# A change to a kernel

A Trainium2 kernel in raw Bass. Each change is traced through the code before it is run; then its result is given, and at the end why.

## The inputs

From the reference program:

~~~python
D_MODEL = 1024
BATCH = 1
SEQ = 256
DEPTH = 2
N_A_LAYERS = DEPTH // 2
N_B_LAYERS = DEPTH - N_A_LAYERS
N_DENSE = (DEPTH + 1) // 2
N_MOE = DEPTH // 2
SSM_WIDTH = D_MODEL
SSM_GROUP = 16
SSM_GROUPS = SSM_WIDTH // SSM_GROUP
SSM_STATE = 64
SSM_CHUNK = 128
DT_MIN = 1e-3
DT_MAX = 1e-1
N_HEADS = 8
QK_NOPE_DIM = 128
QK_ROPE_DIM = 64
V_HEAD_DIM = 128
QK_HEAD_DIM = QK_NOPE_DIM + QK_ROPE_DIM
Q_LORA_RANK = 384
KV_LORA_RANK = 256
ROPE_THETA = 10000.0
Q_BLOCK = 128
SOFTMAX_SCALE = QK_HEAD_DIM ** -0.5
D_FF = 2816
N_EXPERTS = 8
TOP_K = 2
EXPERT_FF = 3584
MOE_BLOCK = 128
NORM_EPS = 1e-6
kernel_name = 'hybrid_s5_mla_moe_yoco'
~~~

The reference program's inputs, by name, type and shape:

~~~text
x: float32 [1, 256, 1024]
c: float32 [1, 1024]
positions: int32 [1, 256]
ada_w: float32 [2, 1024, 6144]
ada_b: float32 [2, 6144]
norm_mix_pre: float32 [2, 1024]
norm_mix_post: float32 [2, 1024]
norm_ffn_pre: float32 [2, 1024]
norm_ffn_post: float32 [2, 1024]
ssm_w_in: float32 [1, 1024, 1024]
ssm_log_step: float32 [1, 64]
ssm_a_re: float32 [1, 64, 64]
ssm_a_im: float32 [1, 64, 64]
ssm_b_re: float32 [1, 64, 64, 16]
ssm_b_im: float32 [1, 64, 64, 16]
ssm_c_re: float32 [1, 64, 16, 64]
ssm_c_im: float32 [1, 64, 16, 64]
ssm_d: float32 [1, 1024]
ssm_w_out: float32 [1, 1024, 2048]
kv_ada_w: float32 [1024, 2048]
kv_ada_b: float32 [2048]
kv_norm: float32 [1024]
mla_w_dkv: float32 [1024, 320]
mla_kv_norm: float32 [256]
mla_w_ukv: float32 [256, 2048]
mla_w_dq: float32 [1, 1024, 384]
mla_q_norm: float32 [1, 384]
mla_w_uq: float32 [1, 384, 1536]
mla_w_o: float32 [1, 1024, 1024]
ffn_w_gu: float32 [1, 1024, 5632]
ffn_w_down: float32 [1, 2816, 1024]
moe_router: float32 [1, 1024, 8]
moe_w_gu: float32 [1, 8, 1024, 7168]
moe_w_down: float32 [1, 8, 3584, 1024]
~~~

## The kernel

This version passes the check below. Parts that the changes do not touch are left out, as marked.

~~~python
import concourse.bass as bass
from concourse import mybir
from contextlib import ExitStack
import numpy as np
FP32 = mybir.dt.float32
FP32R = mybir.dt.float32r
I32 = mybir.dt.int32
U32 = mybir.dt.uint32
ALU = mybir.AluOpType
ACT = mybir.ActivationFunctionType
AX = mybir.AxisListType
P = 128
D = 1024
T = 256
TB = T // P
KD = D // P
BANK = 512
WCOLS = 4096
# ... lines 19 to 25 left out
HEADS, NOPE, ROPE, VD = 8, 128, 64, 128
QLORA, KVLORA = 384, 256
SCALE = float((NOPE + ROPE) ** -0.5)
HALF = ROPE // 2
# ... lines 30 to 32 left out
FG = 256
# ... lines 34 to 44 left out
C_ID, C_MASK, C_TRI, C_ONES, C_IOTA, C_FREQ = 0, 128, 256, 384, 512, 640
# ... lines 46 to 48 left out
V_KVNORM, V_KVLORA, V_QNORM, V_SSMD, V_ADAB, V_C = 64, 72, 74, 77, 85, 197
V_STEP, V_ARE, V_AIM = 205, 237, 269
V_N = 301
A_SHM, A_SCM, A_GM, A_SHF, A_SCF, A_GF, A_KV = 0, 8, 16, 24, 32, 40, 96
# ... lines 53 to 80 left out
def tile_list():
    tiles = [("ada", i, WCOLS) for i in range(4)]
    tiles += [("w_in", i, WCOLS) for i in range(2)]
    tiles += [("ada", i, WCOLS) for i in range(4, ADA_TILES)]
    tiles += [("w_out", i, WCOLS) for i in range(4)]
    tiles += [("ffn_" + kind, g, WCOLS // (1 + (kind == "dn" and 2 * g + 2 > F_GROUPS)))
              for kind, g in tile_order(F_GROUPS)]
# ... lines 88 to 95 stand in the diff
    ctx = ExitStack()
    sems = {}
    def S(name):
        if name not in sems:
            sems[name] = ctx.enter_context(nc.semaphore(name))
        return sems[name]
    at_byte = {}
    def sb(name, cols, dt=FP32, rows=P):
        at_byte[name] = -(-nc.sbuf_base // 32) * 32
        return ctx.enter_context(nc.sbuf_tensor(name, [rows, cols], dt))
    TILES = tile_list()
    N0 = len(TILES)
    AT = {(w, i): n for n, (w, i, _) in enumerate(TILES)}
    SUMMED = [AT["ada", t] for t in DVE_ADA]
    def tile_done(n):
        if n in SUMMED:
            return S("ada_summed"), SUMMED.index(n) + 1
        return S("tile_used"), n + 1 - sum(m < n for m in SUMMED)
    with ctx:
        ring = sb("ring", SLOTS * WCOLS)
        cons = sb("cons", C_N)
        vec = sb("vec", V_N)
        x = sb("x", TB * D)
        xn = sb("xn", TB * D)
        hT = sb("hT", KD * T)
        hsT = sb("hsT", KD * T)
# ... lines 122 to 131 left out
        rope = sb("rope", 2 * TB * HALF)
# ... lines 133 to 135 left out
        work = sb("work", WORK)
# ... lines 137 to 140 left out
        s_hi, s_lo = rounded("s_hi", "xn", 0, KD * T), rounded("s_lo", "hsT", 0, KD * T)
        psum = ctx.enter_context(nc.psum_tensor("psum", [P, 8 * BANK], FP32))
        ident = cons[:, C_ID:C_ID + P]
        ones = cons[:, C_ONES:C_ONES + P]
        iota = cons[:, C_IOTA:C_IOTA + P]
        def bank(b, o=0, n=BANK, p0=0, p1=P):
            return psum[p0:p1, b * BANK + o:b * BANK + o + n]
# ... lines 148 to 157 left out
        def cols(ap, o, n=1):
            return ap[:, o:o + n]
        m = Area()
        b_re, b_im, c_re, c_im = (m.take(1024) for _ in range(4))
# ... lines 162 to 167 left out
        tabs = [(m.take(512), m.take(512)) for _ in range(2)]
        turns, mag, cf_re, cf_im = (m.take(PAIRS) for _ in range(4))
# ... lines 170 to 174 left out
        rot = [cols(xn, 0, 1024), cols(xn, 1024, 1024), cols(hsT, 0, 1024)]
        cn_re = cols(hsT, 1024, 1024)
        bb = [cols(hsT, 0, 1024), cols(hsT, 1024, 1024)]
# ... lines 178 to 185 left out
        ckv = m.take(TB * (KVLORA + 2 * ROPE))
        cq = m.take(TB * QLORA)
        ckvT = m.take(2 * T)
        krT = m.take(T)
        cqT = m.take(3 * T)
        kT = m.take(HEADS * T)
        vv = m.take(TB * HEADS * VD)
        qT = m.take(HEADS * T)
        qr = m.take(TB * HEADS * ROPE)
# ... lines 195 to 199 left out
        oT = hsT
# ... lines 201 to 208 left out
        ye_hi, ye_lo = rounded("ye_hi", "hsT", 0, D), rounded("ye_lo", "hsT", D, D)
        xeT = cols(hsT, 0, D)
        acc = hT
# ... lines 212 to 214 left out
        oh1, oh2, msel, gsel, posn = (m.take(TB * 8) for _ in range(5))
        gg = m.take(3 * TB)
        cnt, over, incl, rank, ones8 = (m.take(8) for _ in range(5))
# ... lines 218 to 225 left out
        def tile_wait(eng, n):
            eng.wait_ge(S(f"tile_loaded{n % SLOTS}"), 16 * (n // SLOTS + 1))
        def tile(n, o=0, w=WCOLS):
            return ring[:, (n % SLOTS) * WCOLS + o:(n % SLOTS) * WCOLS + o + w]
        NORMS = {"mix0": 0, "mix0p": 4, "ffn0": 8, "ffn0p": 12, "mix1": 16, "kvl": 20, "ql": 24,
                 "mix1p": 28, "ffn1": 32, "ffn1p": 36}
# ... lines 232 to 238 stand in the diff
        def _(sp):
            sp.dma_start(vec[:, :], a["vec"]).then_inc(S("vec_loaded"), 16)
            sp.dma_start(cons[:, :], a["cons"]).then_inc(S("cons_loaded"), 16)
            sp.dma_start(x[:, :].rearrange("p (b d) -> p b d", b=TB),
                         a["x"].rearrange("(b p) d -> p b d", p=P)).then_inc(S("x_loaded"), 16)
            for n, (w, i, c) in enumerate(TILES):
# ... lines 245 to 247 left out
                if n == AT["w_in", 1]:
# ... lines 249 to 251 left out
            def expert_tiles(j, e):
                for t in range(E_TILES):
                    kind, g = tile_order(E_GROUPS)[t]
                    n = N0 + t
                    sp.wait_ge(S("tile_used"), tile_done(n - SLOTS)[1] + E_TILES * j)
                    src = a["e_gu"][e, g, :, :] if kind == "gu" else a["e_dn"][e, g, :, :]
                    sp.dma_start(tile(n), src).then_inc(S(f"tile_loaded{n % SLOTS}"), 16)
# ... lines 259 to 262 left out
            with sp.Fori(EXPERTS, ITEMS) as j:
# ... lines 264 to 266 left out
                with sp.Else():
                    sp.nop()
# ... lines 269 to 273 left out
        def _(act):
# ... lines 275 to 278 left out
            def squares(tag, src, junk, wait, n, src1=None):
                k = NORMS[tag]
                act.activation(cols(tab_junk, k // 4), cols(ones, 0), ACT.Sqrt)
                act.wait_ge(S(wait) if isinstance(wait, str) else wait, n)
                act.activation(junk, src, ACT.Square, accum_out=cols(stat, k)).then_inc(S("squares"), 1)
                if src1 is not None:
                    act.activation(cols(hsT, D, D), src1, ACT.Square, accum_out=cols(stat, k + 1)
                                   ).then_inc(S("squares"), 1)
                root(tag)
            def normed(tag):
                k = NORMS[tag] + 2
                act.wait_ge(S("rstd"), k // 4 + 1)
                act.activation(cols(xn, D, D), cols(x, D, D), ACT.Copy, scale=cols(stat, k + 1)
                               ).then_inc(S("normed_act"), 1)
            def modulate(turned, scale, shift, dst):
                for k in ACT_SLICES:
                    act.wait_ge(S("turned"), 4 * TURNED.index(turned) + k // 2 + 1)
                    act.activation(cols(dst, k * T, T), bank(k // 2, (k % 2) * T, T), ACT.Identity,
                                   scale=cols(mcol, scale + k), bias=cols(adaC, shift + k)
                                   ).then_inc(S("mod_act"), 1)
            def ada_row(i, t):
                act.wait_ge(*tile_done(AT["ada", t]))
                if i >= 1:
                    act.wait_ge(S("ada_turned"), i)
                act.activation(rowbuf[0:1, :], bank(6 + i % 2, 0, BANK, 0, 1), ACT.Copy).then_inc(S("ada_row"), 1)
            act.wait_ge(S("vec_loaded"), 16)
            act.activation(cact[:, :], cols(vec, V_C, KD), ACT.Silu).then_inc(S("cact"), 1)
            act.wait_ge(S("cons_loaded"), 16)
            squares("mix0", cols(x, 0, D), cols(xn, 0, D), "x_loaded", 16)
            normed("mix0")
            act.wait_ge(S("theta"), 1)
            act.activation(q[4], q[3], ACT.Sin).then_inc(S("theta_sin"), 1)
            act.activation(q[5], q[3], ACT.Sin, scale=0.5).then_inc(S("theta_sin"), 1)
# ... lines 312 to 314 left out
            modulate("mix0", 0, A_SHM, hT)
            act.wait_ge(S("rope_turns"), 1)
            act.activation(cols(rope, 64, 64), rp[0], ACT.Sin, scale=TWO_PI).then_inc(S("rope_tab"), 1)
            act.activation(cols(rope, 0, 64), rp[1], ACT.Sin, scale=TWO_PI).then_inc(S("rope_tab"), 1)
            def tables(k):
# ... lines 320 to 326 left out
                act.activation(sin, ph_a, ACT.Sin, scale=TWO_PI).then_inc(S("table"), 1)
                act.activation(ph_b, ph_a, ACT.Abs).then_inc(S("phase_abs"), 1)
                act.wait_ge(S("phase_abs"), k + 1)
                act.activation(cos, ph_b, ACT.Sin, scale=-TWO_PI, bias=half_pi).then_inc(S("table"), 1)
            tables(0)
            act.wait_ge(S("blocks_loaded"), 16)
            act.activation(c_im, c_im, ACT.Copy, scale=-1.0).then_inc(S("c_negated"), 1)
            act.wait_ge(*tile_done(AT["w_in", 1]))
            for k in ACT_SLICES:
                act.activation(cols(hT, k * T, T), bank(k // 2, (k % 2) * T, T), ACT.Copy).then_inc(S("u_act"), 1)
            act.wait_ge(S("bb_turned"), 4)
            act.activation(bbT[1], psum[:, 6 * BANK:8 * BANK], ACT.Copy).then_inc(S("bbT_im"), 1)
            act.activation(cn_re, c_re, ACT.Copy, scale=-1.0).then_inc(S("c_negated"), 1)
# ... lines 340 to 346 left out
            for k in range(KD):
                act.wait_ge(S("y_skip"), k + 1)
                act.activation(cols(hT, k * T, T), cols(hT, k * T, T), ACT.Gelu_apprx_tanh
# ... lines 350 to 352 left out
                for k_ in range(KD - 1) if k == KD - 2 else [k] if k == KD - 1 else []:
                    act.wait_ge(S("y_gelu"), k_ + 1)
                    act.activation(s_hi[:, k_ * T:(k_ + 1) * T], cols(hT, k_ * T, T), ACT.Copy
                                   ).then_inc(S("s_hi"), 1)
            def split(q0, n, o, quarters, j=0, first=0):
                for i in range(first, quarters):
# ... lines 359 to 363 left out
                    act.activation(w_hi[qn % 4][:, :], tile(n, i * QUARTER, QUARTER), ACT.Copy
                                   ).then_inc(S("w_hi"), 1)
            split(Q_OUT, AT["w_out", 0], 0, 4)
            for i in range(4):
                if i < 3:
                    split(Q_OUT + 4 * (i + 1), AT["w_out", i + 1], 0, 4)
# ... lines 370 to 383 left out
            split(Q_FFN, AT["ffn_gu", 0], 0, 4)
            squares("ffn0", cols(x, 0, D), cols(hsT, 0, D), "residual_pool", 1)
            normed("ffn0")
            act.wait_ge(S("gates"), 2)
            act.activation(cols(zz, 0, D), psum[:, 4 * BANK:6 * BANK], ACT.Copy).then_inc(S("gate_row"), 1)
            modulate("ffn0", 8, A_SHF, hT)
            for k in range(KD):
# ... lines 391 to 395 left out
                act.activation(s_hi[:, k * T:(k + 1) * T], cols(hT, k * T, T), ACT.Copy).then_inc(S("s_hi"), 1)
            def swiglu(tag, blocks_, groups, h_hi, sg, n0, q0, j):
# ... lines 398 to 407 left out
                def silu(g):
                    act.wait_ge(S("quarter_used"), used("gu", g))
                    for b in range(blocks_):
                        if blocks_ == 2:
                            if g >= 1:
                                act.wait_ge(S(tag + "_h"), 2 * g - 1 + b)
                            src, dst = bank(2 * (g % 2) + b, 0, FG), cols(sg, b * FG, FG)
                        else:
                            if g >= 2:
                                act.wait_ge(S(tag + "_h"), g - 1 + j * groups)
                            src, dst = bank(g % 2, 0, FG), cols(sg, (g % 2) * FG, FG)
                        act.activation(dst, src, ACT.Silu).then_inc(S(tag + "_silu"), 1)
                def turned(g):
# ... lines 421 to 423 left out
                    act.activation(h_hi[:, (g % 2) * 2 * wide:(g % 2 + 1) * 2 * wide],
                                   bank(TURN_BANK[blocks_][g % 2], 0, 2 * wide),
                                   ACT.Copy).then_inc(S(tag + "_hi"), 1)
# ... lines 427 to 446 left out
                    if g + 2 == groups and blocks_ == 1:
                        item_tokens(j + 1)
            swiglu("f", TB, F_GROUPS, f_hi, f_sg, AT["ffn_gu", 0], Q_FFN, 0)
            squares("ffn0p", psum[:, 4 * BANK:6 * BANK], cols(hsT, 0, D), "quarter_used", Q_EXP,
# ... lines 451 to 475 stand in the diff
                for h in range(n):
                    sc = cols(sc_, (s % 2) * BANK + h * nk, nk)
                    i = STEP_AT[s] + h
# ... lines 479 to 484 stand in the diff
                act.wait_ge(S("p_turned"), s + 1)
                if s >= 2:
                    act.wait_ge(S("o"), s - 1)
                act.activation(cols(probT, (s % 2) * BANK, BANK), bank(2 + s % 2), ACT.Copy).then_inc(S("pT"), 1)
            squares("mix1p", psum[:, 4 * BANK:6 * BANK], cols(hsT, 0, D), *tile_done(AT["wo", 1]),
                    psum[:, 6 * BANK:8 * BANK])
            squares("ffn1", cols(x, 0, D), cols(xn, 0, D), "residual_pool", 3)
            normed("ffn1")
            modulate("ffn1", 32, 48 + A_SHF, hT)
            act.wait_ge(S("top_gap"), 1)
            act.activation(cols(gg, 0, TB), cols(gg, 0, TB), ACT.Exp).then_inc(S("gap_exp"), 1)
            def item_tokens(j):
                act.wait_ge(S("dispatched"), 2 * j + 1)
                for k in range(KD // 2):
                    act.activation(cols(xeT, k * P, P), psum[:, 6 * BANK + k * P:6 * BANK + (k + 1) * P],
                                   ACT.Identity, scale=cols(mcol, 32 + k), bias=cols(adaC, 48 + A_SHF + k)
                                   ).then_inc(S("xe_act"), 1)
                act.wait_ge(S("xe_act"), 4 * j + 4)
                act.activation(xe_hi[:, 0:BANK], cols(xeT, 0, BANK), ACT.Copy).then_inc(S("xe_hi"), 1)
                act.wait_ge(S("xe_dve"), 4 * j + 4)
                act.activation(xe_hi[:, BANK:D], cols(xeT, BANK, BANK), ACT.Copy).then_inc(S("xe_hi"), 1)
            def gated_result(j):
# ... lines 507 to 509 left out
                act.activation(ye_hi[:, 0:BANK], bank(4), ACT.Copy, scale=gate_s).then_inc(S("ye_hi"), 1)
# ... lines 511 to 513 left out
            with act.Fori(0, ITEMS) as j:
# ... lines 515 to 517 left out
                with act.Else():
                    act.nop()
            gated_result(n_items)
            squares("ffn1p", cols(acc, 0, D), cols(hsT, 0, D), "experts_done", 1)
        @block.gpsimd
        def _(pool):
# ... lines 524 to 547 left out
                for dst, tab, g in products[2:] if k == KD - 1 else products:
                    pool.tensor_tensor(four(dst), wide(tab, shape), four(g), ALU.mult
                                       ).then_inc(S("rotated"), 1)
            for i in range(3):
                pool.wait_ge(S("scaled"), i + 1)
# ... lines 553 to 558 stand in the diff
                for c in range(2):
                    pool.wait_ge(S("xe_hi"), 2 * j + c + 1)
                    pool.tensor_tensor(xe_lo[:, c * BANK:(c + 1) * BANK], cols(xeT, c * BANK, BANK),
                                       xe_hi[:, c * BANK:(c + 1) * BANK], ALU.subtract).then_inc(S("xe_lo"), 1)
            item_tokens(0)
            with pool.Fori(0, ITEMS) as j:
                with pool.If(j < n_items):
                    item_tokens(j + 1)
                with pool.Else():
                    pool.nop()
        @block.vector
        def _(dve):
            chained = [0]
            def link(ins):
                chained[0] += 1
                ins.then_inc(S("dve_chain"), 1)
                dve.wait_ge(S("dve_chain"), chained[0])
            def mean_root(tag, width, src=None, junk=None, meanwhile=lambda: None):
                k = NORMS[tag]
                if src is not None:
                    link(dve.scalar_tensor_tensor(junk, src, 1.0, src, ALU.mult, ALU.mult,
                                                  accum_out=cols(stat, k + 1)))
                if tag in SQUARED:
                    dve.wait_ge(S("squares"), SQUARED[tag])
                dve.tensor_scalar(cols(stat, k + 2, 2), cols(stat, k, 2), 1.0 / width, EPS, ALU.mult, ALU.add
# ... lines 584 to 588 left out
            def normed(tag):
                mean_root(tag, D, cols(x, D, D), cols(xn, D, D))
                dve.tensor_scalar(cols(xn, 0, D), cols(x, 0, D), cols(stat, NORMS[tag] + 2), None, ALU.mult
                                  ).then_inc(S("normed"), 1)
            def latent_normed(tag, src, width, step):
                mean_root(tag, width, cols(src, step, width), cols(xn, 512, width))
                for b in range(TB):
                    dve.tensor_scalar(cols(src, b * step, width), cols(src, b * step, width),
                                      cols(stat, NORMS[tag] + 2 + b), None, ALU.mult).then_inc(S("normed"), 1)
            def modulate(turned, scale, shift, dst):
                for k in DVE_SLICES:
                    dve.wait_ge(S("turned"), 4 * TURNED.index(turned) + k // 2 + 1)
                    dve.tensor_scalar(cols(dst, k * T, T), bank(k // 2, (k % 2) * T, T), cols(mcol, scale + k),
                                      cols(adaC, shift + k), ALU.mult, ALU.add).then_inc(S("mod_dve"), 1)
            def ada_cols(t, n, rows, sums_):
                dve.wait_ge(S("ada_turned"), rows)
                dve.wait_ge(S("sum_turned"), sums_)
                link(dve.tensor_tensor(cols(adaC, 4 * t, 4 * (n - t)), bank(5, t * 4, 4 * (n - t)),
                                       cols(vec, V_ADAB + 4 * t, 4 * (n - t)), ALU.add))
            def gains(dst, scale, gain):
                return dve.scalar_tensor_tensor(cols(mcol, dst, KD), cols(adaC, scale, KD), 1.0, cols(vec, gain, KD),
                                                ALU.add, ALU.mult)
            def residual(tag, src, gate, dst):
                k = NORMS[tag] + 2
                for b in range(TB):
                    ins = dve.scalar_tensor_tensor(cols(dst, b * D, D), src[b], cols(stat, k + b), gate,
# ... lines 615 to 620 left out
            def whole_turns(dst, src, scale):
                link(dve.tensor_scalar(dst, src, scale, MAGIC, ALU.mult, ALU.add))
# ... lines 623 to 627 left out
            def cos_phase(dst, turn):
                link(dve.tensor_scalar(dst, turn, 0.25, None, ALU.is_gt))
                return dve.scalar_tensor_tensor(dst, turn, 0.25, dst, ALU.add, ALU.subtract)
            def exact_exp(src, t1, t2, power, rq):
                whole_turns(t1, src, 1.4426950408889634)
                link(dve.scalar_tensor_tensor(t2, t1, -LN2_1, src, ALU.mult, ALU.add))
# ... lines 634 to 646 left out
            step, are, aim = (cols(vec, V_STEP + i * PAIRS, PAIRS) for i in range(3))
# ... lines 648 to 656 left out
            normed("mix0")
# ... lines 658 to 676 left out
            def ada_sum(i, t, dst):
                n = AT["ada", t]
                tile_wait(dve, n)
# ... lines 680 to 690 left out
            modulate("mix0", 0, A_SHM, hT)
            dve.wait_ge(S("pos_loaded"), 16)
            link(dve.tensor_copy(rp[3], pos_i[:, :]))
            for b in range(TB):
                link(dve.tensor_scalar(cols(rp[0], b * HALF, HALF), cons[:, C_FREQ:C_FREQ + HALF],
# ... lines 696 to 713 left out
            dve.wait_ge(*tile_done(AT["w_in", 1]))
            for k in DVE_SLICES:
                dve.tensor_copy(cols(hT, k * T, T), bank(k // 2, (k % 2) * T, T)).then_inc(S("u_dve"), 1)
            dve.wait_ge(S("bb_turned"), 2)
            dve.tensor_copy(bbT[0], psum[:, 4 * BANK:6 * BANK]).then_inc(S("bbT_re"), 1)
            dve.wait_ge(S("rope_tab"), 2)
            shape = [P, PAIRS_KT, 2, CHUNK]
            def skip(k):
                dve.wait_ge(S("y_ssm"), k + 1)
                dve.scalar_tensor_tensor(cols(hT, k * T, T), cols(hT, k * T, T), cols(vec, V_SSMD + k),
# ... lines 724 to 727 left out
            for k in range(KD):
                cos, sin = tabs[k % 2]
                v_re, v_im = (psum[:, 0:4 * BANK].rearrange("p (q i c t) -> p q i c t", q=PAIRS_KT, i=2, c=2)[:, :, i]
# ... lines 731 to 760 left out
                    dve.tensor_tensor(dst, last_t[t_], ends[g], ALU.mult).then_inc(S("dve_chain"), 1)
# ... lines 762 to 778 left out
            def split(q0, n, quarters, j=0, first=0, last=True):
# ... lines 780 to 785 left out
                if last:
                    dve.wait_ge(S("w_lo"), q0 + quarters + j * E_QUARTERS)
                    dve.nop().then_inc(S("tile_used"), 1)
            for k in range(KD):
# ... lines 790 to 792 left out
                dve.tensor_tensor(s_lo[:, k * T:(k + 1) * T], cols(hT, k * T, T), s_hi[:, k * T:(k + 1) * T],
                                  ALU.subtract).then_inc(S("s_lo"), 1)
            split(Q_OUT, AT["w_out", 0], 4)
            ada_cols(4, ADA_TILES, ADA_TILES - len(DVE_ADA), len(DVE_ADA))
            for dst, scale, gain in ((8, A_SCF, V_FFNPRE), (16, 48 + A_SCM, V_MIXPRE + 8), (24, A_KV + 8, V_KVNORM),
                                     (32, 48 + A_SCF, V_FFNPRE + 8)):
                gains(dst, scale, gain).then_inc(S("mcols"), 1)
            for i, (g, gain) in enumerate(((A_GM, V_MIXPOST), (A_GF, V_FFNPOST), (48 + A_GM, V_MIXPOST + 8),
                                           (48 + A_GF, V_FFNPOST + 8))):
                dve.tensor_tensor(cols(gcol, i * KD, KD), cols(adaC, g, KD), cols(vec, gain, KD), ALU.mult
                                  ).then_inc(S("mcols"), 1)
            dve.wait_ge(S("mcols"), 8)
            for i in range(4):
                if i < 3:
                    split(Q_OUT + 4 * (i + 1), AT["w_out", i + 1], 4)
# ... lines 808 to 819 left out
            dve.wait_ge(S("gates"), 1)
            residual("mix0p", [cols(zz, b * D, D) for b in range(TB)], psum[:, 6 * BANK:8 * BANK], zz)
            normed("ffn0")
            split(Q_FFN, AT["ffn_gu", 0], 2, last=False)
            modulate("ffn0", 8, A_SHF, hT)
            for k in range(KD):
                dve.wait_ge(S("s_hi"), KD + k + 1)
                dve.tensor_tensor(s_lo[:, k * T:(k + 1) * T], cols(hT, k * T, T), s_hi[:, k * T:(k + 1) * T],
                                  ALU.subtract).then_inc(S("s_lo"), 1)
            split(Q_FFN, AT["ffn_gu", 0], 4, first=2)
# ... lines 830 to 877 left out
                    if g + 2 == groups and blocks_ == 1:
                        item_tokens(j + 1)
            swiglu("f", TB, F_GROUPS, f_h, f_hi, f_lo, f_sg, AT["ffn_gu", 0], Q_FFN, 0)
            y_ = [psum[:, (4 + 2 * b) * BANK:(6 + 2 * b) * BANK] for b in range(TB)]
# ... lines 882 to 889 stand in the diff
                c_, s_ = cols(rope, b * HALF, HALF), cols(rope, 64 + b * HALF, HALF)
                if lead:
                    c_, s_ = (v_.unsqueeze(1).broadcast_to([P, lead, HALF]) for v_ in (c_, s_))
                for dst, u1, u2, f1, f2, op in ((dst1, x1, x2, c_, s_, ALU.subtract), (dst2, x1, x2, s_, c_, ALU.add)):
                    link(dve.tensor_tensor(t1, u1, f1, ALU.mult))
                    link(dve.tensor_tensor(t2, u2, f2, ALU.mult))
                    link(dve.tensor_tensor(dst, t1, t2, op))
# ... lines 897 to 914 stand in the diff
            heads = lambda ap, o: ap.rearrange("p (h d) -> p h d", h=HEADS)[:, :, o:o + HALF]
            rt = [cols(xn, i * 256, 256).rearrange("p (h d) -> p h d", h=HEADS) for i in range(2)]
            for b in range(TB):
                dve.wait_ge(S("qr_"), b + 1)
                dst = cols(qr, b * 512, 512)
                turn(heads(dst, 0), heads(dst, HALF), heads(bank(4 + b), 0), heads(bank(4 + b), HALF), b, HEADS,
                     rt[0], rt[1])
                dve.nop().then_inc(S("qr"), 1)
# ... lines 923 to 963 left out
            dve.wait_ge(S("gate_row"), 2)
            residual("mix1p", y_, cols(xn, D, D), hsT)
            normed("ffn1")
            modulate("ffn1", 32, 48 + A_SHF, hT)
            def item_tokens(j):
                dve.wait_ge(S("dispatched"), 2 * j + 2)
                for k in range(KD // 2, KD):
                    dve.tensor_scalar(cols(xeT, k * P, P), psum[:, 6 * BANK + k * P:6 * BANK + (k + 1) * P],
                                      cols(mcol, 32 + k), cols(adaC, 48 + A_SHF + k), ALU.mult, ALU.add
                                      ).then_inc(S("xe_dve"), 1)
            def item_places(j):
                for b in range(TB):
                    col = b * (ITEMS + 1) + j
                    col = slice(col, col + 1) if isinstance(j, int) else bass.ds(col, 1)
                    dve.tensor_scalar(cols(pm, b * P, P), iota, posj[:, col], None, ALU.is_equal
# ... lines 979 to 985 stand in the diff
            iota8 = cols(iota, 0, 8)
            iota8b = iota8.unsqueeze(1).broadcast_to([P, TB, 8])
            for b in range(TB):
                link(dve.max(cols(mx, b * 8, 8), cols(lg, b * 8, 8)))
# ... lines 990 to 1033 left out
            for b in range(TB):
                for dst, src in ((posj, posn), (gj, gsel)):
                    link(dve.tensor_tensor(by_rank(tmp24), by_rank(sel), over_rank(cols(src, b * 8, 8)), ALU.mult))
# ... lines 1037 to 1054 left out
            def add_result(j):
                for i in range(4):
                    dve.wait_ge(S("combined"), 4 * j + i + 1)
                    dve.tensor_tensor(cols(acc, i * BANK, BANK), cols(acc, i * BANK, BANK), bank(COMB[i]),
                                      ALU.add).then_inc(S("added"), 1)
# ... lines 1060 to 1065 stand in the diff
                    dve.memset(tmp8, 0.0)
                with dve.Else():
                    dve.nop()
            gated_result(n_items)
            add_result(n_items)
            dve.nop().then_inc(S("experts_done"), 1)
            mean_root("ffn1p", D, cols(acc, D, D), cols(hsT, D, D))
            dve.wait_ge(S("gates"), 4)
            for b in range(TB):
                k = NORMS["ffn1p"] + 2
                link(dve.scalar_tensor_tensor(cols(acc, b * D, D), cols(acc, b * D, D), cols(stat, k + b),
                                              psum[:, 0:2 * BANK], ALU.mult, ALU.mult))
                dve.tensor_tensor(cols(x, b * D, D), cols(x, b * D, D), cols(acc, b * D, D), ALU.add
                                  ).then_inc(S("result"), 1)
        @block.tensor
        def _(pe):
            def turned(tag, src):
                for k in range(KD):
                    for b in range(TB):
                        if k == 0:
                            pe.wait_ge(*((S("normed"), NORMED[tag]) if b == 0 else
                                         (S("normed_act"), TURNED.index(tag) + 1)))
                        mm = pe.transpose(bank(k // 2, (k % 2) * T + b * P, P), cols(src, b * D + k * P, P), ident)
                    if k % 2:
                        mm.then_inc(S("turned"), 1)
            def ada(i, t):
                n = AT["ada", t]
                if i >= 2:
                    pe.wait_ge(S("ada_row"), i - 1)
                tile_wait(pe, n)
# ... lines 1096 to 1098 left out
                mm.then_inc(S("tile_used"), 1)
# ... lines 1100 to 1107 left out
            def sum_turn(i, src):
                pe.wait_ge(S("ada_summed"), i + 1)
                for c in range(4):
                    mm = pe.matmul(bank(5, DVE_ADA[i] * 4 + c, 1), cols(src, c * P, P), cols(ones, 0),
                                   start=True, stop=True)
                mm.then_inc(S("sum_turned"), 1)
            def modulated(tag):
                pe.wait_ge(S("mod_act"), 4 * MODULATED.index(tag) + 4)
                pe.wait_ge(S("mod_dve"), 4 * MODULATED.index(tag) + 4)
            def gates(i, b0):
                for k in range(KD):
                    mm = pe.matmul(bank(b0 + k // 4, (k % 4) * P, P), cols(gcol, i * KD + k).broadcast_to([P, P]),
                                   ident, start=True, stop=True)
                mm.then_inc(S("gates"), 1)
# ... lines 1122 to 1125 left out
            def up_product(q0, banks, hi, lo, width, j, parts=None):
                for i in range(4):
# ... lines 1128 to 1130 left out
                    for b, bk in enumerate(banks):
                        for c in range(2):
                            k = 2 * i + c
                            x0 = k * width + b * P
# ... lines 1135 to 1138 left out
            turned("mix0", xn)
# ... lines 1140 to 1144 left out
            modulated("mix0")
            n = AT["w_in", 0]
            tile_wait(pe, n)
            tile_wait(pe, n + 1)
            for c in range(KD):
                for k in range(KD):
                    mm = pe.matmul(bank(c // 2, (c % 2) * T, T), tile(n + k // 4, (k % 4) * D + c * P, P),
                                   cols(hT, k * T, T), start=(k == 0), stop=(k == KD - 1))
                    if c == KD - 1 and k in (3, 7):
                        mm.then_inc(S("tile_used"), 1)
            pe.wait_ge(S("mcol0"), 1)
            for i in range(2):
                pe.wait_ge(S("bb"), i + 1)
                for k in range(KD):
                    mm = pe.transpose(bank(4 + 2 * i + k // 4, (k % 4) * P, P), cols(bb[i], k * P, P), ident)
                    if k % 4 == 3:
                        mm.then_inc(S("bb_turned"), 1)
            def v(k):
                if k >= 1:
                    pe.wait_ge(S("v_read"), 4 * k)
                for i in range(2):
                    for j in range(PAIRS_KT):
                        r = slice(32 * j, 32 * j + 32)
                        mm = pe.matmul(bank(j, i * T, T),
                                       bbT[i][r, k * P:(k + 1) * P], hT[r, k * T:(k + 1) * T],
# ... lines 1170 to 1205 left out
            for i in range(4):
                if i == 1:
                    pe.wait_ge(S("mcols"), 8)
                    gates(0, 6)
# ... lines 1210 to 1213 left out
            gates(1, 4)
            turned("ffn0", xn)
            def swiglu(tag, blocks_, groups, x_hi, x_lo, width, h_, h_hi, h_lo, q0, j):
                wide_ = blocks_ * P
                def up(g):
# ... lines 1219 to 1222 left out
                    up_product(q0 + quarters_before(groups, "gu", g),
                               (2 * (g % 2), 2 * (g % 2) + 1) if blocks_ == 2 else (g % 2,), x_hi, x_lo, width, j,
                               KD if blocks_ == 2 and g == 0 else None)
                def turn(g):
                    pe.wait_ge(S(tag + "_h"), blocks_ * (g + 1 + j * groups))
                    if g >= 2:
                        pe.wait_ge(S(tag + "_lo"), g - 1 + j * groups)
                    if blocks_ == 1 and g == 0:
                        pe.wait_ge(S("gate_s"), j + 2)
                    for i in range(2):
                        for b in range(blocks_):
                            mm = pe.transpose(bank(TURN_BANK[blocks_][g % 2], i * wide_ + b * P, P),
                                              cols(h_, ((g % 2) * blocks_ + b) * FG + i * P, P), ident)
                    mm.then_inc(S(tag + "_turned"), 1)
                def down(g):
                    pe.wait_ge(S(tag + "_lo"), g + 1 + j * groups)
                    if blocks_ == 2 and g == 0:
                        pe.wait_ge(S("gate_row"), 1)
# ... lines 1241 to 1254 left out
                turn(0)
                if blocks_ == 1:
                    pe.wait_ge(S("added"), 4 * (j + 1))
                for g in range(groups):
                    if g + 2 < groups:
                        up(g + 2)
                    elif g + 2 == groups and blocks_ == 1:
                        dispatch(j + 1)
                    if g + 1 < groups:
                        turn(g + 1)
# ... lines 1265 to 1285 stand in the diff
                for k in range(2):
# ... lines 1287 to 1320 stand in the diff
                    for k in range(kk):
# ... lines 1322 to 1344 stand in the diff
                    pe.wait_ge(S("score_max"), s - 1)
                for h in range(h0, h0 + 2 * n, 2):
                    dst = bank(s % 2, (h - h0) // 2 * nk, nk)
                    pe.matmul(dst, cols(qT, h * T + blk * P, P), cols(kT, h * T, nk), start=True, stop=False)
                    r = slice(64 * (h % 2), 64 * (h % 2) + 64)
                    mm = pe.matmul(dst, qrT[r, blk * 512 + (h // 2) * P:blk * 512 + (h // 2 + 1) * P],
                                   krT[r, 0:nk], start=False, stop=True)
                mm.then_inc(S("score"), 1)
            def turn_probs(s):
                blk, h0, n, nk = STEPS[s]
                pe.wait_ge(S("probs"), s + 1)
                if s >= 2:
                    pe.wait_ge(S("pT"), s - 1)
                for c in range(BANK // P):
                    mm = pe.transpose(bank(2 + s % 2, c * P, P), cols(sc_, (s % 2) * BANK + c * P, P), ident)
                mm.then_inc(S("p_turned"), 1)
            def attend(s):
# ... lines 1362 to 1365 left out
                for h in range(n):
                    for kb in range(blk + 1):
                        mm = pe.matmul(bank(4 + s % 2, h * P, P), cols(vv, kb * D + (h0 + 2 * h) * VD, VD),
                                       cols(probT, (s % 2) * BANK + (h * (blk + 1) + kb) * P, P),
                                       start=(kb == 0), stop=(kb == blk))
# ... lines 1371 to 1380 stand in the diff
            pe.wait_ge(S("gate_row"), 2)
            tile_wait(pe, n)
            tile_wait(pe, n + 1)
            for b in range(TB):
                for c in range(2):
                    for k in range(KD):
# ... lines 1387 to 1389 left out
                        if b == TB - 1 and c == 1 and k in (3, 7):
                            mm.then_inc(S("tile_used"), 1)
            turned("ffn1", xn)
            modulated("ffn1")
            pe.wait_ge(S("router_loaded"), 16)
            for b in range(TB):
                for k in range(KD):
                    mm = pe.matmul(bank(4, b * 8, 8), cols(hT, k * T + b * P, P), cols(routerW, k * 8, 8),
                                   start=(k == 0), stop=(k == KD - 1))
                mm.then_inc(S("logits"), 1)
# ... lines 1400 to 1406 left out
            def dispatch(j):
                pe.wait_ge(S("places_of_item"), 4 * (j + 1))
                for k in range(KD):
                    for b in range(TB):
                        mm = pe.matmul(psum[:, 6 * BANK + k * P:6 * BANK + (k + 1) * P],
                                       cols(xn, b * D + k * P, P), cols(pm, b * P, P),
# ... lines 1413 to 1415 left out
            def turn_places(j):
                for b in range(TB):
                    pe.transpose(bank(2, b * P, P), cols(pm, b * P, P), ident)
# ... lines 1419 to 1434 left out
            with pe.Fori(0, ITEMS) as j:
# ... lines 1436 to 1438 left out
                with pe.Else():
                    pe.nop()
            gates(3, 0)
# ... lines 1442 to 1444 left out
def column_tiles(w, width):
    k, n = w.shape
    return np.ascontiguousarray(w.reshape(k // P, P, n // width, width).transpose(2, 1, 0, 3)).reshape(
        n // width, P, -1)
# ... lines 1449 to 1454 left out
def lay_out(i):
# ... lines 1456 to 1463 left out
    c[:, C_FREQ:C_FREQ + HALF] = (10000.0 ** (-np.arange(0, ROPE, 2, dtype=np.float64) / ROPE)).astype(np.float32)
# ... lines 1465 to 1481 left out
    ukv = i["mla_w_ukv"].reshape(KVLORA, HEADS, 2, P).transpose(0, 2, 1, 3).reshape(KVLORA, 2 * D)
    uq = i["mla_w_uq"][0].reshape(QLORA, HEADS, NOPE + ROPE)
    return {
        "x": i["x"][0],
        "vec": np.ascontiguousarray(np.concatenate(parts, 1)),
# ... lines 1487 to 1495 left out
        "dkv": row_tiles(i["mla_w_dkv"], D),
        "dq": row_tiles(i["mla_w_dq"][0], D),
        "ukv": row_tiles(ukv, KVLORA),
        "uqn": row_tiles(np.ascontiguousarray(uq[:, :, :NOPE].reshape(QLORA, D)), QLORA),
        "uqr": row_tiles(np.ascontiguousarray(uq[:, :, NOPE:].reshape(QLORA, 512)), QLORA),
# ... lines 1501 to 1515 left out
~~~

## The check

Each version is built for the chip and then run in the instruction-level simulator with its race detector on. The run must end, and the outputs must be finite and agree with the reference within bounds. A version can fail by a data race, a semaphore race, a deadlock, NaN or inf, wrong values, a read of memory that it has not written, or a refusal by the build. The simulator fills memory that was never written with NaN and refuses most reads of bytes that still belong to an earlier tile.

## Change 1, to the kernel above

~~~diff
--- before.py
+++ after.py
@@ -88,8 +88,8 @@
     tiles.append(("dkv", 0, KD * (KVLORA + ROPE)))
     tiles.append(("dq", 0, KD * QLORA))
     tiles.append(("ukv", 0, WCOLS))
+    tiles.append(("uqr", 0, 3 * 512))
     tiles.append(("uqn", 0, 3 * D))
-    tiles.append(("uqr", 0, 3 * 512))
     tiles += [("wo", i, WCOLS) for i in range(2)]
     return tiles
 def build(nc, a, out):
@@ -232,7 +232,7 @@
         SQUARED = {"mix0": 1, "ffn0": 2, "ffn0p": 4, "mix1": 5, "kvl": 6, "ql": 7, "mix1p": 9, "ffn1": 10, "ffn1p": 11}
         NORMED = {"mix0": 1, "ffn0": 2, "mix1": 3, "kvl": 5, "ql": 7, "ffn1": 8}
         TURNED = ["mix0", "ffn0", "mix1", "ffn1"]
-        MODULATED = ["mix0", "ffn0", "mix1", "kv", "ffn1"]
+        MODULATED = ["mix0", "ffn0", "kv", "mix1", "ffn1"]
         RESIDUALS = ["mix0p", "ffn0p", "mix1p", "ffn1p"]
         ACT_SLICES, DVE_SLICES = (0, 1, 4, 5), (2, 3, 6, 7)
         @block.sync
@@ -451,25 +451,27 @@
                     psum[:, 6 * BANK:8 * BANK])
             squares("mix1", cols(x, 0, D), cols(xn, 0, D), "residual_pool", 2)
             normed("mix1")
+            modulate("mix1", 24, A_KV, hsT)
             modulate("mix1", 16, 48 + A_SHM, hT)
-            modulate("mix1", 24, A_KV, hsT)
             W3 = KVLORA + 2 * ROPE
             squares("kvl", cols(ckv, 0, KVLORA), cols(xn, 0, KVLORA), "ckv", 1)
+            squares("ql", cols(cq, 0, QLORA), cols(xn, 0, QLORA), "cq", 1)
             for k in range(2):
                 act.wait_ge(S("ckv_turned"), 1)
                 act.activation(cols(ckvT, k * T, T), bank(2, k * T, T), ACT.Copy, scale=cols(vec, V_KVLORA + k)
                                ).then_inc(S("ckvT"), 1)
-            squares("ql", cols(cq, 0, QLORA), cols(xn, 0, QLORA), "cq", 1)
-            for k in range(3):
-                act.wait_ge(S("cq_turned"), 1)
-                act.activation(cols(cqT, k * T, T), psum[:, 3 * BANK + k * T:3 * BANK + (k + 1) * T], ACT.Copy,
-                               scale=cols(vec, V_QNORM + k)).then_inc(S("cqT"), 1)
-            for i in range(8):
+            def key_or_query(i):
                 act.wait_ge(S("kq"), i + 1)
                 dst = kT if i < 4 else qT
                 act.activation(cols(dst, (i % 4) * 2 * T, 2 * T), bank(i % 2), ACT.Copy).then_inc(S("kq_out"), 1)
-            act.wait_ge(S("gates"), 3)
-            act.activation(cols(xn, D, D), psum[:, 6 * BANK:8 * BANK], ACT.Copy).then_inc(S("gate_row"), 1)
+            for i in range(4):
+                key_or_query(i)
+            for k in range(3):
+                act.wait_ge(S("cq_turned"), 1)
+                act.activation(cols(cqT, k * T, T), psum[:, 2 * BANK + k * T:2 * BANK + (k + 1) * T], ACT.Copy,
+                               scale=cols(vec, V_QNORM + k)).then_inc(S("cqT"), 1)
+            for i in range(4, 8):
+                key_or_query(i)
             def exps(s):
                 blk, h0, n, nk = STEPS[s]
                 act.wait_ge(S("score_max"), s + 1)
@@ -479,6 +481,8 @@
                     act.activation(sc, sc, ACT.Exp, scale=SCALE, bias=cols(smx, 16 + i), accum_out=cols(smx, 32 + i)
                                    ).then_inc(S("score_exp"), 1)
             exps(0)
+            act.wait_ge(S("gates"), 3)
+            act.activation(cols(xn, D, D), psum[:, 6 * BANK:8 * BANK], ACT.Copy).then_inc(S("gate_row"), 1)
             for s in range(len(STEPS)):
                 if s + 1 < len(STEPS):
                     exps(s + 1)
@@ -553,6 +557,8 @@
                 src = (zz, hsT, hsT)[i]
                 pool.tensor_tensor(cols(x, 0, D), cols(x, 0, D), cols(src, 0, D), ALU.add
                                    ).then_inc(S("residual_pool"), 1)
+            pool.wait_ge(S("logits"), 2)
+            pool.memset(acc[:, :], 0.0).then_inc(S("acc_zeroed"), 1)
             pool.wait_ge(S("items_ready"), 1)
             n_items = pool.value_load(reg_i[0:1, 0:1], min_val=EXPERTS, max_val=ITEMS)
             def item_tokens(j):
@@ -882,8 +888,8 @@
             mean_root("ffn0p", D)
             residual("ffn0p", y_, cols(zz, 0, D), hsT)
             normed("mix1")
+            modulate("mix1", 24, A_KV, hsT)
             modulate("mix1", 16, 48 + A_SHM, hT)
-            modulate("mix1", 24, A_KV, hsT)
             W3 = KVLORA + 2 * ROPE
             R = KVLORA + ROPE
             def turn(dst1, dst2, x1, x2, b, lead, t1, t2):
@@ -897,18 +903,18 @@
             for b in range(TB):
                 dve.wait_ge(S("ckr"), b + 1)
                 o = b * W3
-                link(dve.tensor_copy(cols(ckv, o, KVLORA), bank(b, 0, KVLORA)))
+                link(dve.tensor_copy(cols(ckv, o, KVLORA), bank(6 + b, 0, KVLORA)))
                 k1, k2 = o + KVLORA, o + KVLORA + HALF
-                turn(cols(ckv, k1, HALF), cols(ckv, k2, HALF), bank(b, KVLORA, HALF), bank(b, KVLORA + HALF, HALF),
+                turn(cols(ckv, k1, HALF), cols(ckv, k2, HALF), bank(6 + b, KVLORA, HALF), bank(6 + b, KVLORA + HALF, HALF),
                      b, 0, cols(ratmp, 0, HALF), cols(ratmp, HALF, HALF))
                 dve.tensor_copy(cols(ckv, o + R, ROPE), cols(ckv, k1, ROPE)).then_inc(S("ckv"), 1)
             latent_normed("kvl", ckv, KVLORA, W3)
             for b in range(TB):
                 dve.wait_ge(S("cq_"), b + 1)
-                dve.tensor_copy(cols(cq, b * QLORA, QLORA), bank(b, 0, QLORA)).then_inc(S("cq"), 1)
+                dve.tensor_copy(cols(cq, b * QLORA, QLORA), bank(4 + b, 0, QLORA)).then_inc(S("cq"), 1)
+            latent_normed("ql", cq, QLORA, QLORA)
             dve.wait_ge(S("ckv_turned"), 1)
             dve.tensor_copy(krT, bank(3, 0, T)).then_inc(S("krT"), 1)
-            latent_normed("ql", cq, QLORA, QLORA)
             for i in range(TB * 2):
                 dve.wait_ge(S("v_kv"), i + 1)
                 dve.tensor_copy(cols(vv, i * BANK, BANK), bank(4 + i)).then_inc(S("vv"), 1)
@@ -979,7 +985,6 @@
                                       ).then_inc(S("places_of_item"), 1)
                     dve.tensor_copy(cols(gate_t, b), gj[:, col]).then_inc(S("places_of_item"), 1)
             dve.wait_ge(S("logits"), 2)
-            link(dve.memset(acc[:, :], 0.0))
             link(dve.memset(ones8, 1.0))
             link(dve.tensor_copy(lg, bank(4, 0, TB * 8)))
             by_block = lambda ap: ap.rearrange("p (b e) -> p b e", b=TB)
@@ -1060,6 +1065,7 @@
                 dve.wait_ge(S("added"), 4 * (j + 1))
             dve.tensor_scalar(pT[:, :], cols(cons, 0, T), 0.0, None, ALU.mult).then_inc(S("pT_e"), 1)
             dve.memset(gate_s, 0.0).then_inc(S("gate_s"), 1)
+            dve.wait_ge(S("acc_zeroed"), 1)
             with dve.Fori(0, ITEMS) as j:
                 with dve.If(j < n_items):
                     swiglu("e", 1, E_GROUPS, e_h, e_hi, e_lo, e_sg, N0, Q_EXP, j)
@@ -1265,21 +1271,16 @@
                     down(g)
             swiglu("f", TB, F_GROUPS, s_hi, s_lo, T, f_h, f_hi, f_lo, Q_FFN, 0)
             turned("mix1", xn)
-            for tag, name, done, width in (("kv", "dkv", "ckr", KVLORA + ROPE), ("mix1", "dq", "cq_", QLORA)):
-                src = hsT if tag == "kv" else hT
+            for tag, src, name, done, width, b0 in (("kv", hsT, "dkv", "ckr", KVLORA + ROPE, 6),
+                                                    ("mix1", hT, "dq", "cq_", QLORA, 4)):
                 n = AT[name, 0]
-                modulated("kv")
-                if tag == "mix1":
-                    pe.wait_ge(S("ckv"), 2)
+                modulated(tag)
                 tile_wait(pe, n)
                 for b in range(TB):
                     for k in range(KD):
-                        mm = pe.matmul(bank(b, 0, width), cols(src, k * T + b * P, P), tile(n, k * width, width),
-                                       start=(k == 0), stop=(k == KD - 1))
+                        mm = pe.matmul(bank(b0 + b, 0, width), cols(src, k * T + b * P, P),
+                                       tile(n, k * width, width), start=(k == 0), stop=(k == KD - 1))
                     mm.then_inc(S(done), 1)
-            pe.wait_ge(S("cq"), 2)
-            for _ in range(2):
-                pe.nop().then_inc(S("tile_used"), 1)
             W3 = KVLORA + 2 * ROPE
             pe.wait_ge(S("normed"), NORMED["kvl"])
             for b in range(TB):
@@ -1287,34 +1288,10 @@
                     pe.transpose(bank(2, k * T + b * P, P), cols(ckv, b * W3 + k * P, P), ident)
                 mm = pe.transpose(bank(3, b * P, P), cols(ckv, b * W3 + KVLORA, P), ident)
             mm.then_inc(S("ckv_turned"), 1)
-            pe.wait_ge(S("normed"), NORMED["ql"])
-            pe.wait_ge(S("krT"), 1)
-            for b in range(TB):
-                for k in range(3):
-                    mm = pe.transpose(psum[:, 3 * BANK + k * T + b * P:3 * BANK + k * T + (b + 1) * P],
-                                      cols(cq, b * QLORA + k * P, P), ident)
-            mm.then_inc(S("cq_turned"), 1)
-            for i in range(8):
-                key = i < 4
-                n = AT["ukv" if key else "uqn", 0]
-                width, kk = (2 * D, 2) if key else (D, 3)
-                src = ckvT if key else cqT
-                if i == 0:
-                    tile_wait(pe, n)
-                    pe.wait_ge(S("ckvT"), 2)
-                if i == 4:
-                    nv = AT["ukv", 0]
-                    pe.wait_ge(S("cqT"), 3)
-                    for b in range(TB):
-                        for c in range(2):
-                            for k in range(2):
-                                mm = pe.matmul(bank(4 + 2 * b + c), cols(ckvT, k * T + b * P, P),
-                                               tile(nv, k * 2 * D + D + c * BANK, BANK), start=(k == 0),
-                                               stop=(k == 1))
-                            mm.then_inc(S("v_kv"), 1)
-                    pe.wait_ge(S("vv"), 4)
-                    pe.nop().then_inc(S("tile_used"), 1)
-                    tile_wait(pe, n)
+            pe.wait_ge(S("cq"), 2)
+            for _ in range(2):
+                pe.nop().then_inc(S("tile_used"), 1)
+            def keys_or_queries(i, n, width, src, kk):
                 if i >= 2:
                     pe.wait_ge(S("kq_out"), i - 1)
                 for h in range(2):
@@ -1322,23 +1299,48 @@
                         mm = pe.matmul(bank(i % 2, h * T, T), tile(n, k * width + (2 * (i % 4) + h) * P, P),
                                        cols(src, k * T, T), start=(k == 0), stop=(k == kk - 1))
                 mm.then_inc(S("kq"), 1)
-            pe.wait_ge(S("kq_out"), 8)
-            pe.nop().then_inc(S("tile_used"), 1)
+            n = AT["ukv", 0]
+            tile_wait(pe, n)
+            pe.wait_ge(S("ckvT"), 2)
+            for i in range(4):
+                keys_or_queries(i, n, 2 * D, ckvT, 2)
+            pe.wait_ge(S("normed"), NORMED["ql"])
+            pe.wait_ge(S("krT"), 1)
+            for b in range(TB):
+                for k in range(3):
+                    mm = pe.transpose(psum[:, 2 * BANK + k * T + b * P:2 * BANK + k * T + (b + 1) * P],
+                                      cols(cq, b * QLORA + k * P, P), ident)
+            mm.then_inc(S("cq_turned"), 1)
+            for b in range(TB):
+                for c in range(2):
+                    for k in range(2):
+                        mm = pe.matmul(bank(4 + 2 * b + c), cols(ckvT, k * T + b * P, P),
+                                       tile(n, k * 2 * D + D + c * BANK, BANK), start=(k == 0), stop=(k == 1))
+                    mm.then_inc(S("v_kv"), 1)
             n = AT["uqr", 0]
             tile_wait(pe, n)
-            for b in range(TB):
+            pe.wait_ge(S("cqT"), 3)
+            for b in range(TB):
+                pe.wait_ge(S("vv"), b + 1)
                 for k in range(3):
                     mm = pe.matmul(bank(4 + b), cols(cqT, k * T + b * P, P), tile(n, k * 512, 512), start=(k == 0),
                                    stop=(k == 2))
                 mm.then_inc(S("qr_"), 1)
+            pe.wait_ge(S("vv"), 4)
+            for _ in range(2):
+                pe.nop().then_inc(S("tile_used"), 1)
+            n = AT["uqn", 0]
+            tile_wait(pe, n)
+            for i in range(4, 8):
+                keys_or_queries(i, n, D, cqT, 3)
             pe.wait_ge(S("qr"), 2)
-            pe.nop().then_inc(S("tile_used"), 1)
             for b in range(TB):
                 for k in range(4):
                     mm = pe.transpose(bank(6 + b, k * P, P), cols(qr, b * 512 + k * P, P), ident)
                 mm.then_inc(S("qr_turned"), 1)
+            pe.wait_ge(S("kq_out"), 8)
+            pe.nop().then_inc(S("tile_used"), 1)
             pe.wait_ge(S("qrT"), 2)
-            gates(2, 6)
             def scores(s):
                 blk, h0, n, nk = STEPS[s]
                 if s >= 2:
@@ -1371,10 +1373,11 @@
                 mm.then_inc(S("o"), 1)
             scores(0)
             scores(1)
+            gates(2, 6)
             for s in range(len(STEPS)):
-                turn_probs(s)
                 if s + 2 < len(STEPS):
                     scores(s + 2)
+                turn_probs(s)
                 attend(s)
             pe.wait_ge(S("oT"), len(STEPS))
             n = AT["wo", 0]
~~~

### Trace

1. The hunks in order.
   - Tile list: `uqr` now precedes `uqn`.
   - `MODULATED`: kv is index 2, mix1 index 3.
   - ACT: kv modulate first; `ql` squares before the ckvT copies; cqT read from bank 2; `gate_row` copy after `exps(0)`.
   - Pool: new `memset` of `acc`, semaphore `acc_zeroed`.
   - DVE: kv modulate first; ckv read from banks 6 and 7, cq from 4 and 5; `latent_normed("ql")` moved before the `ckv_turned` wait and the krT copy; its `acc` memset removed; a wait on `acc_zeroed` added.
   - PE: dkv and dq products to banks 6/7 and 4/5, without the `ckv` wait; the `cq` wait moved after the ckv transposes; keys, cq transposes, values, uqr, uqn reordered; tile releases regrouped; `gates(2, 6)` after `scores(1)`; `scores(s + 2)` before `turn_probs(s)`.

2. Modulation counts. ACT and DVE each increment four times per modulate: mix0 4, ffn0 8, kv 12, mix1 16. `modulated("kv")` waits for 4*2+4 = 12 and `modulated("mix1")` for 16. Both engines write `hsT` first. Is the Pool's residual read of `hsT[0:D]` finished? ACT `squares("mix1")` waits `residual_pool` 2, and the PE turns wait `normed_act`, so both writers stand behind it. Closed.

3. Banks 4 to 7 for dkv and dq. They held `y_`, read by `residual("ffn0p")`. PE reaches these products after `turned("mix1", xn)`, which needs `normed` 3, produced by DVE after that residual. ACT's square reads of the same banks feed the statistics that the residual uses. The banks are free.

4. Banks 2 and 3. The ckv transposes write them after `modulated("mix1")`, hence after all modulate reads. The cq transposes write columns 2*512 to 2*512+767, in banks 2 and 3, after `ckvT` 2 and `krT` 1. The ACT source now also starts at 2*BANK, so writer and reader agree. Each 128-column block lies within one bank. No conflict.

5. Values and uqr. `v_kv` fills banks 4, 5, 6, 7; `ckv` reads of 6 and 7 precede normed kvl, and `cq` 2 is waited for 4 and 5. qr_ with b=0 writes bank 4 after `vv` 1, b=1 writes bank 5 after `vv` 2. The qr transposes into 6 and 7 come after `vv` 4. `gates(2, 6)` comes after `qrT` 2. These accesses are ordered.

6. Keys and queries. i=2 waits `kq_out` 1, i=4 waits 3, i=7 waits 6; ACT copies i=0..3, then cqT, then i=4..7. PE emits cq transposes after key 3 and needs `krT`, which DVE now issues after `latent_normed("ql")`. That needs `squares` 7, and ACT issues the ql squares before its ckvT copies. ACT's ql squares wait only `cq` 1. No cycle appears: DVE's cq copies need only `cq_`, produced before the ckv transposes.

7. DVE order around cq. Does the moved `latent_normed` read cq before its write is known to be complete? The lines are now:
   `dve.tensor_copy(cols(cq, b * QLORA, QLORA), bank(4 + b, 0, QLORA)).then_inc(S("cq"), 1)` for b=0, 1, then `latent_normed("ql", cq, QLORA, QLORA)`.
   Its first instruction, from `mean_root`, is `link(dve.scalar_tensor_tensor(junk, src, 1.0, src, ...))` with src = `cols(cq, 384, 384)`. The b=1 copy writes exactly columns 384..767. Between them DVE issues no wait: `link` waits after its instruction, and the `squares` wait comes after it as well. The `cq_` waits concern the PE product only.

8. What ordered this before? The old code had `dve.wait_ge(S("ckv_turned"), 1)` between them. Old PE waited `cq` 2 before the ckv transposes that increment `ckv_turned`, so DVE had transitive proof that both copies were complete. Now the reader precedes that wait, and PE's `cq` wait has also moved after `ckv_turned`. Both halves of the chain are gone. The Trainium skill's VectorE page states that the DRAIN does not make a same-engine read-after-write safe and that a semaphore or one intervening DVE op removes the stale read; without them the tail of a tile just written is read stale. The krT copy, once an intervening operation, has moved too.

9. Comparison with kvl: there the ckv latent columns are written by `link(dve.tensor_copy(...))`, whose wait completes before the statistic. The final unlinked copy writes only columns from `o + R`, outside the 256 that are read. So the kvl path holds, and the cq path has no counterpart.

10. Tile releases. The first two nops follow `cq` 2, which covers dkv and dq. The second pair follows `vv` 4 and stands for ukv and uqr. The values and earlier keys are covered. For uqr, the b=1 product waits `vv` 2 and signals `qr_`; no wait on `qr_` or `qr` stands before the nops. The PSUM page of the Trainium skill says an increment on a nop can fire while a matmul is in flight. SP may therefore reload uqr's slot while `tile(n, k * 512, 512)` is still read. Previously `qr` 2 was waited first. SLOTS is on a left-out line, but the expert tiles follow, so the slot is reused. This is a second unordered pair.

11. The `acc` memset. Pool waits `logits` 2, by which time the router has read `hT`. DVE waits `acc_zeroed` before the item loop that adds. SBUF memset is legal on GpSimd. Covered.

12. Attention. `scores(s + 2)` waits `score_max` s+1 before rewriting bank s%2, so moving it ahead of `turn_probs(s)` breaks no bank rule. `gate_row` overwrites `xn[D:2D]` after the mix1 turns; the rotation temporaries sit in `xn[0:512]`, and the PE gates product is awaited through `gates` 3. Nothing further is found.

13. Weighing. The cq read after an unwaited write on DVE exists on every schedule and is met first; the uqr release follows later. Neither stalls the run by itself. The forecast is that the race detector reports the read of `cq` in `latent_normed("ql")`.

Verdict before the run: it fails with a data race (chance of passing: 6 in 100).

### Result

The version failed with a data race.

~~~text
RaceCondition: Single-core race (core 0)
READ(work) without proper synchronization with prior op WRITE(work) which is DVE instruction #674, but this READ is only synchronized with DVE instructions through #670.
Prior Instruction I-3194 : DVE TensorCopy wait:S[cq_]>=2 out=[dt.float32@work_set+1152:[[14000, 128], [1, 384]]] in=[dt.float32@psum_set+2560:[[4096, 128], [1, 384]]]  update:S[cq]++1
Current Instruction I-3195 : DVE TensorScalarPtr out=[dt.float32@xn_set+512:[[2048, 128], [1, 384]], dt.float32@stat_set+25:[[40, 128], [1, 1]]] in=[dt.float32@work_set+1152:[[14000, 128], [1, 384]], 1, dt.float32@work_set+1152:[[14000, 128], [1, 384]]] op0=AluOpType.mult reverse0=False op1=AluOpType.mult reverse1=False apply_transpose=False is_tensor_scalar_addr=False is_scalar_tensor_tensor=True is_tensor_tensor_scan=False negate_second_output=False  update:S[dve_chain]++1
~~~

## Trying a fix

Steps 7 and 8 found it: I-3194, DVE #674, writes work+1152 and raises `cq`; I-3195 reads it while synchronized through #670. The statistic needs `cq` 2 first. Step 10's early uqr release needs `qr_` 2 before the PE nops.

~~~diff
--- before.py
+++ after.py
@@ -913,4 +913,5 @@
                 dve.wait_ge(S("cq_"), b + 1)
                 dve.tensor_copy(cols(cq, b * QLORA, QLORA), bank(4 + b, 0, QLORA)).then_inc(S("cq"), 1)
+            dve.wait_ge(S("cq"), 2)
             latent_normed("ql", cq, QLORA, QLORA)
             dve.wait_ge(S("ckv_turned"), 1)
@@ -1328,4 +1329,5 @@
                 mm.then_inc(S("qr_"), 1)
             pe.wait_ge(S("vv"), 4)
+            pe.wait_ge(S("qr_"), 2)
             for _ in range(2):
                 pe.nop().then_inc(S("tile_used"), 1)
~~~

Both `cq` increments come from copies issued before the new DVE wait, and both `qr_` increments from products issued before the new PE wait, so neither can deadlock. The statistic then reads finished columns, and SP reloads the uqr slot only after its products. No count changes. The remaining risk is a fault in the reordered banks, the Pool memset or left-out lines that the first report hid; the trace found the printed orders sound. Chance of passing: 80 in 100.

The patched version passed the check.

The run confirms that the two waits together pass the check; the patched version was not run on a chip. The `cq` wait cures the reported race. No run tested the `qr_` wait alone, so its need rests on the code. The patch keeps the whole reordering.

## Why change 1 failed

The message's rule decides the case: a read needs proof that the write is complete, even on one engine, and `link` waits only after its own instruction. Before the change, the PE's `cq` wait ahead of the ckv transposes and the DVE's `ckv_turned` wait gave that proof. Harm on a chip is possible (not run): a stale tail would spoil the sum of squares for block 1.

The trace in hindsight. Steps 7 and 8 decided it, and they hold. Step 10 rested partly on left-out lines, since the value of `SLOTS` and part of the SP loop are not printed; its missing wait on `qr_` is printed, and the patched version supplies it. The results do not settle whether the checker would have reported that release. The passing run supports the bank, count and deadlock closures of steps 2 to 6, 11 and 12 in the simulator only.

To carry over. When a same-engine reader is moved ahead of a wait on another engine's semaphore, check whether that wait was what proved the reader's own engine had completed the write, and whether the other engine's half of the chain moved as well.
